# A change to a kernel

A Trainium2 kernel in Tile. Each change is traced through the code before it is run; then its result is given, and at the end why.

## The inputs

From the reference program:

~~~python
D_MODEL = 1024
BATCH = 1
SEQ = 2048
DEPTH = 1
PLE_DIM = 256
ROPE_THETA = 10000.0
RMS_EPS = 1e-6
Q_BLOCK = 128
D_MIX = D_MODEL
DIFF_WIDTH = D_MIX // 2
DIFF_HEADS = 4
DIFF_HD = DIFF_WIDTH // (2 * DIFF_HEADS)
MLA_WIDTH = D_MIX - DIFF_WIDTH
MLA_HEADS = 8
MLA_NOPE = 64
MLA_ROPE = 32
MLA_V = MLA_WIDTH // MLA_HEADS
MLA_Q_LORA = 384
MLA_KV_LORA = 128
SPLIT_SIZES = (DIFF_WIDTH, DIFF_WIDTH, DIFF_WIDTH, DIFF_WIDTH,
               MLA_Q_LORA, MLA_KV_LORA, MLA_ROPE, MLA_WIDTH)
D_IN = sum(SPLIT_SIZES)
kernel_name = "hymba_diffattn_mla_parallel_heads"
_drawn_inputs = setup_inputs
def setup_inputs(seed: int = 0) -> dict:
    key = jax.random.key(seed)
    ks = jax.random.split(key, 16)
    nrm = jax.random.normal
    f32 = jnp.float32
    x = nrm(ks[0], (BATCH, SEQ, D_MODEL), f32)
    p = nrm(ks[1], (DEPTH, BATCH, SEQ, PLE_DIM), f32)
    offset = jax.random.randint(ks[2], (BATCH, 1), 0, 1024, dtype=jnp.int32)
    positions = (offset + jnp.arange(SEQ, dtype=jnp.int32)[None, :]).astype(jnp.int32)
    norm_g = 1.0 + 0.02 * nrm(ks[3], (DEPTH, D_MODEL), f32)
    w_in = nrm(ks[4], (DEPTH, D_MODEL, D_IN), f32) * D_MODEL ** -0.5
    diff_lambda = 0.1 * nrm(ks[5], (DEPTH, 4, DIFF_HD), f32)
    diff_subln_g = 1.0 + 0.02 * nrm(ks[6], (DEPTH, 2 * DIFF_HD), f32)
    mla_q_norm_g = 1.0 + 0.02 * nrm(ks[7], (DEPTH, MLA_Q_LORA), f32)
    w_uq = nrm(ks[8], (DEPTH, MLA_Q_LORA, MLA_HEADS * (MLA_NOPE + MLA_ROPE)), f32) * MLA_Q_LORA ** -0.5
    mla_kv_norm_g = 1.0 + 0.02 * nrm(ks[9], (DEPTH, MLA_KV_LORA), f32)
    w_ukv = nrm(ks[10], (DEPTH, MLA_KV_LORA, MLA_HEADS * (MLA_NOPE + MLA_V)), f32) * MLA_KV_LORA ** -0.5
    w_out = nrm(ks[11], (DEPTH, D_MIX, D_MODEL), f32) * D_MIX ** -0.5
    w_ple = nrm(ks[12], (DEPTH, PLE_DIM, D_MODEL), f32) * PLE_DIM ** -0.5
    w_ple_gate = nrm(ks[13], (DEPTH, D_MODEL, D_MODEL), f32) * D_MODEL ** -0.5
    final_norm_g = 1.0 + 0.02 * nrm(ks[14], (D_MODEL,), f32)
    return {"x": x, "p": p, "positions": positions, "norm_g": norm_g, "w_in": w_in,
            "diff_lambda": diff_lambda, "diff_subln_g": diff_subln_g,
            "mla_q_norm_g": mla_q_norm_g, "w_uq": w_uq, "mla_kv_norm_g": mla_kv_norm_g,
            "w_ukv": w_ukv, "w_out": w_out, "w_ple": w_ple, "w_ple_gate": w_ple_gate,
            "final_norm_g": final_norm_g}
def setup_inputs(seed=0):
    import zlib
    import numpy as np
    out = dict(_drawn_inputs(seed))
    spreads = {}
    factors = {'norm_g': 4.945,
     'diff_lambda': 3.1,
     'diff_subln_g': 8.0,
     'mla_q_norm_g': 8.0,
     'mla_kv_norm_g': 8.0,
     'final_norm_g': 2.873}
    for name, (base, spread) in spreads.items():
        noise = np.random.default_rng([zlib.crc32(name.encode()), seed]).standard_normal(out[name].shape)
        drawn = base * np.exp(spread * noise) if base else spread * noise
        out[name] = __import__('jax').numpy.asarray(drawn.astype(out[name].dtype))
    for name, factor in factors.items():
        out[name] = (out[name] * factor).astype(out[name].dtype)
    return out
~~~

## The kernel

This version passes the check below. Parts that the changes do not touch are left out, as marked.

~~~python
from contextlib import ExitStack
from functools import partial
import concourse.bass as bass
import concourse.tile as tile
from concourse import mybir
from concourse._compat import with_exitstack
F32 = mybir.dt.float32
F32R = mybir.dt.float32r
BF16 = mybir.dt.bfloat16
I32 = mybir.dt.int32
AF = mybir.ActivationFunctionType
ALU = mybir.AluOpType
AX = mybir.AxisListType
PSUM = bass.MemoryType.PSUM
DRAM = bass.MemoryType.DRAM
P = 128
S = 2048
D = 1024
KT = D // P
NB = S // P
NT = S // 512
EPS = 1e-6
LAM_INIT = 0.2
TWO_PI = 6.283185307179586
# ... lines 25 to 27 left out
MAGIC = 12582912.0
PI_LO = 3.1415925
MARGIN = 20
RHO = 0.95
SLACK = 0.8
QB = 3
HE = 6
WN = 6
PES = 4
PEL = (3,)
SUB = 3
LAG = 3
GAP = 2
DROP = 3
TAIL = 2
def merge(a, b):
# ... lines 44 to 46 left out
    while i < len(a) or j < len(b):
        if j >= len(b) or (i < len(a) and fa + a[i][0] / ta <= fb + b[j][0] / tb):
            fa += a[i][0] / ta
            a[i][1]()
            i += 1
        else:
            fb += b[j][0] / tb
            b[j][1]()
            j += 1
@with_exitstack
def tile_hymba(ctx, tc, a, out):
    nc = tc.nc
    V, A, G, T = nc.vector, nc.scalar, nc.gpsimd, nc.tensor
    dram = ctx.enter_context(tc.tile_pool(name="dram", bufs=1, space=DRAM))
    def scratch(name, shape, dt=F32):
        return dram.tile(shape, dt, name=name)
# ... lines 63 to 74 left out
    const = ctx.enter_context(tc.tile_pool(name="const", bufs=1))
    ident = const.tile([P, P], F32, name="ident")
    norm_g = const.tile([P, KT], F32, name="norm_g")
    nc.sync.dma_start(out=norm_g, in_=a["norm_g"])
    qg = const.tile([P, 3], F32, name="qg")
    kg = const.tile([P, 1], F32, name="kg")
    ident_b = const.tile([P, P], BF16, name="ident_b")
    mask_b = const.tile([P, P], BF16, name="mask_b")
    ones = const.tile([P, 1], F32, name="ones")
    V.memset(ones, 1.0)
    half = const.tile([P, NB], F32, name="half")
    V.memset(half, -0.5)
    hpi = const.tile([P, 1], F32, name="hpi")
    V.memset(hpi, TWO_PI / 4)
    r_all = const.tile([P, NB], F32, name="r_all")
    neglam = const.tile([P, 1], F32, name="neglam")
    sg = const.tile([P, P], F32, name="sg")
    def rsqrt_mean(dst, ss, n, w):
        V.tensor_scalar(dst, ss, scalar1=1.0 / n, scalar2=EPS, op0=ALU.mult, op1=ALU.add)
        G.tensor_tensor(dst, dst, half[:, :w], op=ALU.pow)
    def split_ps(hi, lo, ps):
        A.copy(hi, ps)
        V.tensor_sub(lo, ps, hi.bitcast(F32))
    xpool = ctx.enter_context(tc.tile_pool(name="xpool", bufs=6))
    KV = {}
    def load_pair(pr):
        def keys(t):
            if t == 0:
                KV[pr] = [xpool.tile([P, 2, NT, 512], F32R, name="kall", tag="big") for _ in range(2)]
            for e in range(2):
                for i in range(2):
                    x = KV[pr][e][:, i, t]
                    nc.sync.dma_start(out=x[0:64].bitcast(F32), in_=k_s[pr][t][i, 64 * e:64 * e + 64])
                    nc.sync.dma_start(out=x[64:97 - i].bitcast(F32), in_=kr_s[t][i, 0:33 - i])
        def vals(t):
            if t == 0:
                v = xpool.tile([P, NT, 4, 2, 130], F32R, name="vall", tag="vbig", bufs=2)
                KV[pr].append(v)
                G.memset(v[:, :, :, :, 128:130].bitcast(F32), 1.0)
            v = KV[pr][2]
            for j in range(4):
                nc.sync.dma_start(out=v[:, t, j, :, 0:128].bitcast(F32),
                                  in_=v_s[t][j, :, 2 * pr * P:2 * (pr + 1) * P].rearrange("p (e d) -> p e d", d=P))
        return [lambda t=t: keys(t) for t in range(NT)], [lambda t=t: vals(t) for t in range(NT)]
    def keys_of(pr, e, c):
        return KV[pr][e][:, 0, c], KV[pr][e][:, 1, c]
    QH = {}
    QL = {}
    mrow = const.tile([P, 512], BF16, name="mrow")
    V.memset(mrow[:, :384], 0.0)
    home = {}
    def load_q(pr, t, tiles=None):
        for e in range(2):
            if tiles is None:
                qh, ql = (home["sb"].tile([P, 512], F32R, name=f"Q{x}", tag=f"Q{x}{e}", bufs=QB) for x in "HL")
            else:
                qh, ql = tiles[:, e, 0], tiles[:, e, 1]
            QH[pr, t, e], QL[pr, t, e] = qh, ql
            hf, r0 = (2 * pr + e) // 4, (2 * pr + e) % 4 * 32
            for i, x in enumerate((qh, ql)):
                nc.sync.dma_start(out=x[0:64].bitcast(F32), in_=q_s[pr][t][i, 64 * e:64 * e + 64])
                nc.sync.dma_start(out=x[64:96].bitcast(F32), in_=qr_s[t][i, hf, r0:r0 + 32])
    def prep(pr, t):
        box = {}
        def rmax(e, j, c):
            if (e, j, c) == (e, 0, 0):
                box[e] = home["sb"].tile([P, 4, 4], F32, name="mx", tag="mx", bufs=2)
            q = QH[pr, t, e][0:96, j * P:(j + 1) * P]
            w = 512 if c < t else (j + 1) * P
            pm = home["ps"].tile([P, 512], F32, name="pm", tag=home["tag"])
            T.matmul(pm[:, :w], lhsT=q, rhs=keys_of(pr, e, c)[0][0:96, :w], start=True, stop=True)
            if c < t:
                V.reduce_max(box[e][:, j, c:c + 1], pm, axis=AX.X)
            else:
                V.tensor_tensor_reduce(out=pm[:, :w], in0=pm[:, :w], in1=mrow[:, 512 - w:], scale=1.0,
                                       scalar=-3.0e38, op0=ALU.add, op1=ALU.max,
                                       accum_out=box[e][:, j, c:c + 1])
        def row(e):
            m4 = box[e][:, :, 0]
            if t > 0:
                m4 = home["sb"].tile([P, 4], F32, name="m4", tag="m4", bufs=2)
                V.reduce_max(m4, box[e][:, :, :t + 1], axis=AX.X)
            pm = home["ps"].tile([P, 512], F32, name="pm4", tag=home["tag"])
            T.transpose(pm[:4, :P], m4, ident)
            mr = home["row"]([4, P], F32R, name="mr")
            A.mul(mr, pm[:4, :P], -1.0)
            for j in range(4):
                nc.sync.dma_start(out=QH[pr, t, e][96:97, j * P:(j + 1) * P].bitcast(F32),
                                  in_=mr[j:j + 1, :].bitcast(F32))
        return [[(0.23, 0.7 if c < t else 0.3 + 0.13 * j, lambda e=e, j=j, c=c: rmax(e, j, c)) for j in range(4)
                 for c in range(t + 1)] + [(0.11, 0.1, lambda e=e: row(e))] for e in range(2)]
    with ExitStack() as c1:
        first = c1.enter_context(ExitStack())
        raw = first.enter_context(tc.tile_pool(name="p1raw", bufs=3))
        tab = first.enter_context(tc.tile_pool(name="p1t", bufs=1))
        sm = first.enter_context(tc.tile_pool(name="p1s", bufs=1))
        trig = c1.enter_context(tc.tile_pool(name="p1c", bufs=1, side="right"))
        cosn = trig.tile([P, NB, 16], F32, name="cosn")
        sinn = trig.tile([P, NB, 16], F32, name="sinn")
        wpool = c1.enter_context(tc.tile_pool(name="p1w", bufs=10, side="right"))
        ev = c1.enter_context(tc.tile_pool(name="p1ev", bufs=7, side="right"))
        ps = c1.enter_context(tc.tile_pool(name="p1ps", bufs=5, space=PSUM))
        pst = c1.enter_context(tc.tile_pool(name="p1pst", bufs=3, space=PSUM))
# ... lines 178 to 180 left out
        def load_x(t, k):
            if k == 0:
                tg = dict(tag="big") if t < 3 else dict(tag="vbig", bufs=2)
                xh[t] = xpool.tile([P, KT, 512], F32R, name=f"xh{t}", **tg)
                xl[t] = xpool.tile([P, KT, 512], F32R, name=f"xl{t}", **tg)
            xr = (raw if t > 0 else ev).tile([P, 512], F32, name="xr", tag="raw" if t > 0 else "e")
            nc.sync.dma_start(out=xr, in_=a["xT"][k * P:(k + 1) * P, t * 512:(t + 1) * 512])
            A.mul(xh[t][:, k], xr, norm_g[:, k:k + 1])
            if k == 0:
                sq[t] = tab.tile([P, 512], F32, name="sq", tag="sq")
                A.activation(sq[t], xr, AF.Square)
            else:
                s1 = ev.tile([P, 512], F32, name="s1", tag="e")
# ... lines 194 to 197 left out
        def load_w(c0, w, also=None):
            hs, ls_ = [], []
            for k in range(KT):
                if also is not None:
                    load_x(also, k)
                wr = raw.tile([P, 512], F32, name="wr", tag="raw")
                nc.sync.dma_start(out=wr[:, :w], in_=a["w_in"][k * P:(k + 1) * P, c0:c0 + w])
                h = wpool.tile([P, 512], F32R, name="wh", tag="wh")
                l = wpool.tile([P, 512], F32R, name="wl", tag="wl")
                V.tensor_copy(h[:, :w], wr[:, :w])
                V.tensor_sub(l[:, :w], wr[:, :w], h[:, :w].bitcast(F32))
                hs.append(h)
                ls_.append(l)
            return hs, ls_
        def mm_s(b, wh, wl, w):
            t, o = b // 4, (b % 4) * P
            pt = ps.tile([P, 512], F32, name="ps")
            for k in range(KT):
                h, l = xh[t][:, k, o:o + P], xl[t][:, k, o:o + P]
                T.matmul(pt[:, :w], lhsT=h, rhs=wh[k][:, :w], start=(k == 0), stop=False)
                T.matmul(pt[:, :w], lhsT=h, rhs=wl[k][:, :w], start=False, stop=False)
                T.matmul(pt[:, :w], lhsT=l, rhs=wh[k][:, :w], start=False, stop=(k == KT - 1))
            return pt
        def norms(t):
            pn = pst.tile([P, 512], F32, name="pn", tag="tp")
            for j in range(4):
                T.matmul(pn[:, j:j + 1], lhsT=sq[t][:, j * P:(j + 1) * P], rhs=ones, start=True, stop=True)
            rt = r_all[:, 4 * t:4 * t + 4]
            rsqrt_mean(rt, pn[:, 0:4], D, 4)
        inv = sm.tile([P, 2], F32, name="inv", bufs=1)
        inv16 = sm.tile([P, 16], F32, name="inv16", bufs=1)
        pin = sm.tile([P, NB], I32, name="pin", bufs=1)
        pf = sm.tile([P, NB], F32, name="pf", bufs=1)
        def sincos(ang, cos, sin, shape):
            n = tab.tile(shape, F32, name="sc_n", tag="te", bufs=7)
            r = tab.tile(shape, F32, name="sc_r", tag="te", bufs=7)
            V.tensor_scalar(n, ang, scalar1=1.0 / TWO_PI, scalar2=MAGIC, op0=ALU.mult, op1=ALU.add)
            V.tensor_scalar_add(n, n, -MAGIC)
            V.scalar_tensor_tensor(r, n, -C1, ang, op0=ALU.mult, op1=ALU.add)
            V.scalar_tensor_tensor(r, n, -C2, r, op0=ALU.mult, op1=ALU.add)
            V.scalar_tensor_tensor(r, n, -C3, r, op0=ALU.mult, op1=ALU.add)
            V.tensor_scalar(r, r, scalar1=-PI_LO, scalar2=PI_LO, op0=ALU.max, op1=ALU.min)
            A.activation(n, r, AF.Abs)
            A.activation(sin, r, AF.Sin)
            A.activation(cos, n, AF.Sin, scale=-1.0, bias=hpi)
        def tables():
            mraw = ev.tile([P, P], F32, name="mraw", tag="e")
            nc.sync.dma_start(out=mraw, in_=a["c_mask"])
            V.tensor_copy(mask_b, mraw)
            V.tensor_copy(mrow[:, 384:], mraw)
            ld = ev.tile([P, 4, 64], F32, name="ld", tag="e")
            nc.sync.dma_start(out=ld, in_=a["diff_lambda"].partition_broadcast(P))
            lp = ev.tile([P, 2, 64], F32, name="lp", tag="e")
            V.tensor_mul(lp, ld[:, 0::2, :], ld[:, 1::2, :])
            ls = sm.tile([P, 2], F32, name="ls", bufs=1)
            V.reduce_sum(ls, lp, axis=AX.X)
            A.activation(ls, ls, AF.Exp)
            V.tensor_sub(neglam, ls[:, 1:2], ls[:, 0:1])
            V.tensor_scalar_add(neglam, neglam, -LAM_INIT)
            rtp = pst.tile([P, 512], F32, name="rtp", tag="tp")
            T.transpose(rtp[:NB, :P], r_all, ident)
            rT = ev.tile([NB, P], F32, name="rT", tag="e")
            V.tensor_copy(rT, rtp[:NB, :P])
            nc.sync.dma_start(out=rr_s, in_=rT)
            nc.sync.dma_start(out=inv, in_=a["c_inv"])
            for c in range(S // 256):
                sl = slice(c * 256, (c + 1) * 256)
                pi = tab.tile([P, 256], I32, name="pi", tag="te", bufs=7)
                nc.sync.dma_start(out=pi, in_=a["pos_row"][sl].partition_broadcast(P))
                rb = tab.tile([P, 256], F32, name="rb", tag="te", bufs=7)
                nc.sync.dma_start(out=rb, in_=rr_s[2 * c:2 * c + 2, :].rearrange("b p -> (b p)").partition_broadcast(P))
                ang = tab.tile([P, 256], F32, name="ang", tag="te", bufs=7)
                V.tensor_copy(ang, pi)
                V.tensor_scalar_mul(ang, ang, inv[:, 0:1])
                tcos = tab.tile([P, 256], F32, name="tcos", tag="te", bufs=7)
                tsin = tab.tile([P, 256], F32, name="tsin", tag="te", bufs=7)
                sincos(ang, tcos, tsin, [P, 256])
                V.tensor_mul(tcos, tcos, rb)
                V.scalar_tensor_tensor(tsin, tsin, inv[:, 1:2], rb, op0=ALU.mult, op1=ALU.mult)
                o = slice(c % 2 * 256, c % 2 * 256 + 256)
                nc.sync.dma_start(out=tab_s[c // 2][0][:, o], in_=tcos)
                nc.sync.dma_start(out=tab_s[c // 2][1][:, o], in_=tsin)
            nc.sync.dma_start(out=pin, in_=a["pos_col"])
            V.tensor_copy(pf, pin)
            nc.sync.dma_start(out=inv16, in_=a["c_inv16"].partition_broadcast(P))
            angn = tab.tile([P, NB, 16], F32, name="angn", tag="te", bufs=7)
            for b in range(NB):
                V.tensor_scalar_mul(angn[:, b], inv16, pf[:, b:b + 1])
            sincos(angn, cosn, sinn, [P, NB, 16])
        warm = sm.tile([P, 1], F32, name="warm", bufs=1)
        A.activation(warm, ones, AF.Silu)
        wg = load_w(1536, 512, also=0)
        nc.sync.dma_start(out=ident, in_=a["c_ident"])
        nc.sync.dma_start(out=qg, in_=a["qg"])
        nc.sync.dma_start(out=kg, in_=a["kg"])
        V.tensor_copy(ident_b, ident)
        def gate_evac(b, pt, c0, w, g0):
            gt = ev.tile([P, 512], F32, name="gt", tag="e")
            A.activation(gt[:, :w], pt[:, c0:c0 + w], AF.Silu, scale=r_all[:, b:b + 1])
            nc.sync.dma_start(out=gate_s[b][:, g0:g0 + w], in_=gt[:, :w])
        for b in range(NB):
            if b == 3 * NB // 4:
                wn = load_w(1024, 512)
            pt = mm_s(b, *wg, 512)
            if b % 4 == 0:
                norms(b // 4)
            gate_evac(b, pt, 0, 512, 0)
            t = b // 4 + 1
            if t < NT:
                for k in range(2):
                    load_x(t, b % 4 * 2 + k)
        wg, wn = wn, load_w(0, 512)
        tables()
        for b in range(NB):
            pt = mm_s(b, *wg, 512)
            vt = ev.tile([P, 512], F32, name="vt", tag="e")
            A.mul(vt, pt, r_all[:, b:b + 1])
            nc.sync.dma_start(out=dv_s[b // 4][(b % 4) * P:(b % 4 + 1) * P, :], in_=vt)
        for m in range(2):
            wg, wn = wn, (load_w(512, 512) if m == 0 else load_w(2560, 272))
            for t in range(NT):
                tcos = tab.tile([P, 512], F32, name="tcos2", tag="tc")
                tsin = tab.tile([P, 512], F32, name="tsin2", tag="ts")
                nc.sync.dma_start(out=tcos, in_=tab_s[t][0])
                nc.sync.dma_start(out=tsin, in_=tab_s[t][1])
                for g in range(4):
                    pt = ps.tile([P, 512], F32, name="ps")
                    for k in range(KT):
                        h, l = wg[0][k][:, g * P:(g + 1) * P], wg[1][k][:, g * P:(g + 1) * P]
                        T.matmul(pt, lhsT=h, rhs=xh[t][:, k], start=(k == 0), stop=False)
                        T.matmul(pt, lhsT=h, rhs=xl[t][:, k], start=False, stop=False)
                        T.matmul(pt, lhsT=l, rhs=xh[t][:, k], start=False, stop=(k == KT - 1))
                    t1 = ev.tile([P, 512], F32, name="t1", tag="e")
                    t2 = ev.tile([P, 512], F32, name="t2", tag="e")
                    V.tensor_mul(t1, pt, tcos)
                    for q in range(4):
                        V.tensor_mul(t2[32 * (q ^ 1):32 * (q ^ 1) + 32], pt[32 * q:32 * q + 32],
                                     tsin[32 * q:32 * q + 32])
                    G.tensor_add(t1, t1, t2)
                    th = ev.tile([P, 512], F32R, name="th", tag="e")
                    tl = ev.tile([P, 512], F32R, name="tl", tag="e")
                    A.copy(th, t1)
                    G.tensor_sub(tl, t1, th.bitcast(F32))
                    for i, x in enumerate((th, tl)):
                        nc.sync.dma_start(out=dq_s[m][t][i, g], in_=x.bitcast(F32))
        wg, wn = wn, load_w(2832, 272)
        krn = [tab.tile([P, 8, 32], F32, name="krn", tag="te", bufs=7) for _ in range(2)]
        for b in range(NB):
            pt = mm_s(b, *wg, 272)
            gate_evac(b, pt, 32, 240, 512)
            kx = tab.tile([P, 32], F32, name="kx", tag="kx", bufs=2)
            A.mul(kx, pt[:, 0:32], r_all[:, b:b + 1])
            kt2 = tab.tile([P, 32], F32, name="kt2", tag="kt2", bufs=2)
            V.tensor_mul(krn[b // 8][:, b % 8, 0:16], kx[:, 0:16], cosn[:, b])
            V.tensor_mul(krn[b // 8][:, b % 8, 16:32], kx[:, 16:32], cosn[:, b])
            V.tensor_mul(kt2[:, 0:16], kx[:, 16:32], sinn[:, b])
            V.tensor_mul(kt2[:, 16:32], kx[:, 0:16], sinn[:, b])
            V.tensor_sub(krn[b // 8][:, b % 8, 0:16], krn[b // 8][:, b % 8, 0:16], kt2[:, 0:16])
            V.tensor_add(krn[b // 8][:, b % 8, 16:32], krn[b // 8][:, b % 8, 16:32], kt2[:, 16:32])
        wg, wn = wn, load_w(2048, 512)
        def k_turn(t):
            tp = pst.tile([P, 512], F32, name="tpk", tag="tp")
            for j in range(4):
                T.transpose(tp[:32, j * P:(j + 1) * P], krn[t // 2][:, t % 2 * 4 + j], ident)
            kh = ev.tile([33, 512], F32R, name="krh", tag="e")
            kl = ev.tile([32, 512], F32R, name="krl", tag="e")
            V.memset(kh[32:33].bitcast(F32), 1.0)
            split_ps(kh[0:32], kl, tp[:32])
            nc.sync.dma_start(out=kr_s[t][0], in_=kh.bitcast(F32))
            nc.sync.dma_start(out=kr_s[t][1, 0:32], in_=kl.bitcast(F32))
        for b in range(NB):
            pt = mm_s(b, *wg, 272)
            gate_evac(b, pt, 0, 272, 752)
            if b < NT:
                k_turn(b)
        urt = [[wpool.tile([P, 2, 256], F32R, name="ur", tag=tg) for _ in range(2)] for tg in ("wh", "wl")]
        urh, url = ([x[k // 2][:, k % 2] for k in range(3)] for x in urt)
        for k in range(3):
            wr = raw.tile([P, 512], F32, name="wr2", tag="raw")
            nc.sync.dma_start(out=wr[:, :256], in_=a["w_uq"][k * P:(k + 1) * P, 512:768])
            A.mul(urh[k], wr[:, :256], qg[:, k:k + 1])
            V.scalar_tensor_tensor(url[k], wr[:, :256], qg[:, k:k + 1], urh[k].bitcast(F32), op0=ALU.mult,
                                   op1=ALU.subtract)
        first.close()
        upw = c1.enter_context(tc.tile_pool(name="p1u", bufs=1))
        uqh = upw.tile([P, 3, 512], F32R, name="uqh")
        uql = upw.tile([P, 3, 512], F32R, name="uql")
        uk = [[upw.tile([P, 512], F32R, name=f"uk{v}{i}") for i in range(2)] for v in range(2)]
        def load_up(src, g, hi, lo):
            wst = ev.tile([P, 512], F32, name="wst", tag="e")
            nc.sync.dma_start(out=wst, in_=src)
            A.mul(hi, wst, g)
            V.scalar_tensor_tensor(lo, wst, g, hi.bitcast(F32), op0=ALU.mult, op1=ALU.subtract)
# ... lines 391 to 396 left out
        def latent(b):
            pt = mm_s(b, *wn, 512)
            cx = cxs[b] = ev.tile([P, 512], F32, name="cx", tag="e")
            A.mul(cx, pt, r_all[:, b:b + 1])
            s2 = ev.tile([P, 2], F32, name="s2", tag="s2", bufs=4)
            A.activation(pt[:, :384], cx[:, :384], AF.Square, accum_out=s2[:, 0:1])
            A.activation(pt[:, 384:], cx[:, 384:], AF.Square, accum_out=s2[:, 1:2])
            V.tensor_scalar(s2[:, 0:1], s2[:, 0:1], scalar1=1.0 / 384, scalar2=EPS, op0=ALU.mult, op1=ALU.add)
            V.tensor_scalar(s2[:, 1:2], s2[:, 1:2], scalar1=1.0 / 128, scalar2=EPS, op0=ALU.mult, op1=ALU.add)
            G.tensor_tensor(s2, s2, half[:, :2], op=ALU.pow)
            V.tensor_scalar_mul(cx[:, :384], cx[:, :384], s2[:, 0:1])
            V.tensor_scalar_mul(cx[:, 384:], cx[:, 384:], s2[:, 1:2])
        def turn(b):
            t, cx = b // 4, cxs[b]
            if b % 4 == 0:
                cT[t] = xpool.tile([P, 2, 4, 512], F32R, name=f"cT{t}", tag="big")
            tp = pst.tile([P, 4, P], F32, name="tpc", tag="tp")
            for j in range(4):
                T.transpose(tp[:, j], cx[:, j * P:(j + 1) * P], ident)
            o = (b % 4) * P
            split_ps(cT[t][:, 0, :, o:o + P], cT[t][:, 1, :, o:o + P], tp)
        def q_rotary(b):
            t, j = b // 4, b % 4
            pt = ps.tile([P, 512], F32, name="ps")
            for k in range(3):
                h, l = cT[t][:, 0, k, j * P:(j + 1) * P], cT[t][:, 1, k, j * P:(j + 1) * P]
                T.matmul(pt[:, :256], lhsT=h, rhs=urh[k], start=(k == 0), stop=False)
                T.matmul(pt[:, :256], lhsT=h, rhs=url[k], start=False, stop=False)
                T.matmul(pt[:, :256], lhsT=l, rhs=urh[k], start=False, stop=(k == 2))
            pv = pt[:, :256].rearrange("p (h d) -> p h d", d=32)
            qn = ev.tile([P, 256], F32, name="qn", tag="e")
            qv = qn.rearrange("p (h d) -> p h d", d=32)
            cb = cosn[:, b:b + 1, :].broadcast_to([P, 8, 16])
            sn = sinn[:, b:b + 1, :].broadcast_to([P, 8, 16])
            qt2 = ev.tile([P, 8, 32], F32, name="qt2", tag="e")
            V.tensor_mul(qv[:, :, 0:16], pv[:, :, 0:16], cb)
            V.tensor_mul(qv[:, :, 16:32], pv[:, :, 16:32], cb)
            V.tensor_mul(qt2[:, :, 0:16], pv[:, :, 16:32], sn)
            V.tensor_mul(qt2[:, :, 16:32], pv[:, :, 0:16], sn)
            V.tensor_sub(qv[:, :, 0:16], qv[:, :, 0:16], qt2[:, :, 0:16])
            V.tensor_add(qv[:, :, 16:32], qv[:, :, 16:32], qt2[:, :, 16:32])
            qns[b] = qn
        def q_turn(b):
            t, j, qn = b // 4, b % 4, qns.pop(b)
            tp = pst.tile([P, 2, P], F32, name="tpq", tag="tp")
            for hf in range(2):
                T.transpose(tp[:, hf], qn[:, hf * P:(hf + 1) * P], ident)
            qh = ev.tile([P, 2, P], F32R, name="qrh", tag="e")
            ql = ev.tile([P, 2, P], F32R, name="qrl", tag="e")
            split_ps(qh, ql, tp)
            for i, x in enumerate((qh, ql)):
                nc.sync.dma_start(out=qr_s[t][i, :, :, j * P:(j + 1) * P].rearrange("f p s -> p f s"), in_=x.bitcast(F32))
        box = []
        pair0 = load_pair(0)
        home.update(sb=upw, ps=pst, tag="tp", row=partial(ev.tile, tag="e"))
        maxes = []
        def stage():
            if not box:
                box.append(xpool.tile([P, 4, 2, 512], F32R, name="stage", tag="big"))
            box.append(None)
            return box[0][:, len(box) % 4]
        def up(t):
            c = cT[t]
            def keys(pr):
                pk = ps.tile([P, 512], F32, name="ps")
                wh, wl = (x[:, pr * P:(pr + 1) * P] for x in uk[0])
                T.matmul(pk, lhsT=wh, rhs=c[:, 0, 3], start=True, stop=False)
                T.matmul(pk, lhsT=wh, rhs=c[:, 1, 3], start=False, stop=False)
                T.matmul(pk, lhsT=wl, rhs=c[:, 0, 3], start=False, stop=True)
                put(pk, k_s[pr][t])
            def queries(pr):
                pq = ps.tile([P, 512], F32, name="ps")
                for k in range(3):
                    wh, wl = (x[:, k, pr * P:(pr + 1) * P] for x in (uqh, uql))
                    T.matmul(pq, lhsT=wh, rhs=c[:, 0, k], start=(k == 0), stop=False)
                    T.matmul(pq, lhsT=wh, rhs=c[:, 1, k], start=False, stop=False)
                    T.matmul(pq, lhsT=wl, rhs=c[:, 0, k], start=False, stop=(k == 2))
                put(pq, q_s[pr][t])
            def put(src, to):
                x = stage()
                split_ps(x[:, 0], x[:, 1], src)
                nc.sync.dma_start(out=to.rearrange("i p s -> p i s"), in_=x.bitcast(F32))
            def values(j):
                pv = ps.tile([P, 512], F32, name="ps")
                ch, cl = c[:, 0, 3, j * P:(j + 1) * P], c[:, 1, 3, j * P:(j + 1) * P]
                T.matmul(pv, lhsT=ch, rhs=uk[1][0], start=True, stop=False)
                T.matmul(pv, lhsT=ch, rhs=uk[1][1], start=False, stop=False)
                T.matmul(pv, lhsT=cl, rhs=uk[1][0], start=False, stop=True)
                x = stage().rearrange("p i s -> p (i s)").rearrange("p (h i d) -> p h i d", i=2, d=64)
                pvv = pv.rearrange("p (h d) -> p h d", d=64)
                split_ps(x[:, :, 1], x[:, :, 0], pvv)
                nc.sync.dma_start(out=v_s[t][j], in_=x.rearrange("p h i d -> p (h i d)").bitcast(F32))
            return [lambda pr=pr, f=f: f(pr) for pr in range(4) for f in (keys, queries, values)]
        turned, fresh, ups = 0, [], []
        for b in range(NB + 3):
            n = min(b, NB, max(0, 2 * (b - 3)))
            if b < NB:
                latent(b)
            for x in sorted(qns):
                q_turn(x)
            for x in fresh:
                q_rotary(x)
            fresh = list(range(turned, n))
            for x in fresh:
                turn(x)
            n_up = 3 if b >= 8 else 0
            for f in ups[:n_up]:
                f()
            if b in (12, 16):
                pair0[0].pop(0)()
            if b == NB:
                q0 = xpool.tile([P, 2, 2, 2, 512], F32R, name="q0", tag="vbig", bufs=2)
                for t in range(2):
                    load_q(0, t, q0[:, t])
                    maxes += [f for x in prep(0, t) for _, _, f in x]
                pair0[1].pop(0)()
                pair0[1].pop(0)()
            ups = ups[n_up:] + [f for t in range(turned // 4, n // 4) for f in up(t)]
            turned = n
        for i, f in enumerate(ups):
            f()
            for g in maxes[:2]:
                g()
            maxes = maxes[2:]
            if len(ups) - 1 - i == 12:
                pair0[0].pop(0)()
                pair0[1].pop(0)()
            if len(ups) - 1 - i == 9:
                pair0[0].pop(0)()
        for g in maxes:
            g()
        pair0[1].pop(0)()
    heads = {}
    def load_head(h):
        ts = list(range(NT)) if h % 2 == 0 else list(reversed(range(NT)))
        hd = heads[h] = {}
        def begin():
            for t in ts:
                tg = dict(tag="vbig", bufs=2) if h % 2 == 1 and t >= 2 else dict(tag="big")
                hd[t] = xpool.tile([P, 7, 512], F32R, name="hd", **tg)
        def one(t, m, i):
            for j in range(2 + i * 2):
                nc.sync.dma_start(out=hd[t][64 * (j % 2):64 * (j % 2) + 64, 3 * m + i + j // 2].bitcast(F32),
                                  in_=dq_s[i][t][j // 2 if i == 1 else j, h, m * 64:(m + 1) * 64, :])
        def val(t):
            nc.sync.dma_start(out=hd[t][:, 6].bitcast(F32).rearrange("p (j d) -> p j d", d=P),
                              in_=dv_s[t][:, h * P:(h + 1) * P].rearrange("(j p) d -> p j d", p=P))
        tasks = [(0, begin)] + [(0.5, lambda t=t, m=m, i=i: one(t, m, i)) for m in range(2) for i in range(2) for t in ts]
        return tasks + [(0.1, lambda t=t: val(t)) for t in ts]
    SC_M = 96.0 ** -0.5
    with ExitStack() as c2:
        wp = c2.enter_context(tc.tile_pool(name="p2k", bufs=1, reuse_waits="tile"))
        sb = c2.enter_context(tc.tile_pool(name="p2s", bufs=2, reuse_waits="tile"))
        ps_m = c2.enter_context(tc.tile_pool(name="p2psm", bufs=3, space=PSUM, reuse_waits="tile"))
        ps_s = c2.enter_context(tc.tile_pool(name="p2pss", bufs=3, space=PSUM, reuse_waits="tile"))
        ps_o = c2.enter_context(tc.tile_pool(name="p2pso", bufs=1, space=PSUM, reuse_waits="tile"))
        home.update(sb=sb, ps=ps_m, tag="m", row=partial(sb.tile, tag="mr", bufs=4))
        s3 = c2.enter_context(tc.tile_pool(name="p2s3", bufs=6, reuse_waits="tile"))
        waiting = []
        def defer(n, f, who):
            waiting.append([n, f, who])
        def tick():
            for x in waiting:
                x[0] -= 1
            while waiting and min(x[0] for x in waiting) <= 0:
                i = next(i for i, x in enumerate(waiting) if x[0] <= 0)
                waiting.pop(i)[1]()
        sel = wp.tile([P, 65], F32, name="sel")
        V.memset(sel[:, 0:64], 0.0)
        V.memset(sel[:, 64:65], 1.0)
        selh = wp.tile([P, 65], F32R, name="selh")
        V.tensor_copy(selh, sel)
        class Run:
            def __init__(self, pr, t, e):
                self.pr, self.t, self.e, self.n = pr, t, e, 4 * (t + 1)
                self.p = {}
            def by_pe(self, kc):
                return kc >= 2 and kc < 4 * self.t and kc % PES in PEL
            def where(self, kc):
                c, j = kc // 4, kc % 4
                return c, j, j * P if c == self.t else 0
            def scores(self, kc):
                pr, t, e = self.pr, self.t, self.e
                qh, ql = QH[pr, t, e], QL[pr, t, e]
                pt = ps_s.tile([P, 512], F32, name="pst")
                ph = s3.tile([P, 512], F32R, name="ph", tag="ph", bufs=LAG + GAP + 2)
                c, j, o = self.where(kc)
# ... lines 584 to 593 left out
                if kc == 0:
                    self.acc = sb.tile([P, 512], F32, name="acc", tag="acc")
# ... lines 596 to 599 left out
                elif not self.by_pe(kc):
                    eng = V if (pr, t) == (3, 3) and kc % TAIL == TAIL - 1 else G
                    eng.tensor_add(self.acc[:, o:], ph[:, o:].bitcast(F32), self.acc[:, o:])
            def error(self, kc, pt, ph, o):
                pl = s3.tile([P, 512], F32R, name="pl", tag="pl")
                self.p[kc] = ph, pl
                V.tensor_sub(pl[:, o:], pt[:, o:], ph[:, o:].bitcast(F32))
            def av(self, kc):
                if kc == 0:
                    self.po = ps_o.tile([P, 512], F32, name="po", tag="po")
                    self.po2 = ps_o.tile([P, 512], F32, name="po2", tag="po2")
                ph, pl = self.p.pop(kc)
                c, j, o = self.where(kc)
                vv = KV[self.pr][2][:, c, j, self.e]
                T.matmul(self.po[:, o:], lhsT=vv[:, 0:128], rhs=ph[:, o:], start=(kc == 0), stop=(kc == self.n - 1))
                T.matmul(self.po2[:65, o:], lhsT=vv[:, 64:129], rhs=pl[:, o:], start=(kc == 0), stop=False)
                if self.by_pe(kc):
                    T.matmul(self.po2[:65, o:], lhsT=selh, rhs=ph[:, o:], start=False, stop=False)
            def gather(self):
                T.matmul(self.po2[:65], lhsT=sel, rhs=self.acc, start=False, stop=True)
                ot = self.ot = sb.tile([P, 512], F32, name="ot", tag="ot", bufs=1)
                u = sb.tile([64, 512], F32, name="u", tag="u", bufs=1)
                A.copy(ot[:65], self.po2[:65])
                A.copy(u, self.po[64:128])
                defer(1, lambda: V.tensor_add(ot[0:64], self.po[0:64], ot[0:64]), self)
                defer(2, lambda: G.tensor_add(ot[0:64], ot[0:64], u), self)
            def store(self):
                while any(x[2] is self for x in waiting):
                    tick()
                pz = ps_m.tile([P, 4, P], F32, name="pz", tag="m")
                for j in range(4):
                    T.transpose(pz[:, j, 0:65], self.ot[0:65, j * P:(j + 1) * P], ident[0:65, 0:65])
                rs = sb.tile([P, 4, 1], F32, name="rs", tag="rs")
                V.reciprocal(rs, pz[:, :, 64:65])
                zt = sb.tile([P, 4, 64], F32, name="zt", tag="zt", bufs=1)
                V.tensor_mul(zt, pz[:, :, 0:64], rs.broadcast_to([P, 4, 64]))
                h0 = (2 * self.pr + self.e) * 64
                nc.sync.dma_start(out=zm_s[self.t][:, h0:h0 + 64].rearrange("(j p) d -> p j d", p=P), in_=zt)
        def stream(runs):
# ... lines 639 to 641 left out
            for i, (r, kc) in enumerate(seq):
                if kc == 0:
                    first = i
                at = i + LAG if first == 0 else max(i + LAG, first + LAG + GAP + kc // 2)
                when.setdefault(at, []).append(i)
            main, start, late, i = [], [], {}, 0
            while i < len(seq) or any(x >= i for x in when) or any(x >= i for x in late):
                if i < len(seq):
                    r, kc = seq[i]
                    w = 1 - r.where(kc)[2] / 512
                    if kc == 0:
                        start.append(len(main))
                    main.append((0.7 * w, 0.6 * w, lambda r=r, kc=kc: r.scores(kc)))
                for x in when.get(i, ()):
                    r, kc = seq[x]
                    w = 1 - r.where(kc)[2] / 512
                    main.append((0.47 * w, 0, lambda r=r, kc=kc: r.av(kc)))
                    if kc == r.n - 1:
                        main.append((0.9, 0.7, r.gather))
                        late[i + DROP] = r
                if i in late:
                    main.append((0.4, 0.6, late[i].store))
                i += 1
            assert len(late) == len(runs)
# ... lines 666 to 669 left out
        for i, (pr, t) in enumerate(steps):
            early = start[max(0, 2 * (i - QB + 1))]
            if i > 1:
                loads.append((early, lambda pr=pr, t=t: load_q(pr, t)))
            if t == 0 and pr > 0:
                ks, vs = load_pair(pr)
                loads += [(start[8 * pr - 5 + n], f) for n, f in enumerate(ks)]
                loads += [(start[8 * pr - 4 + n] + 4, f) for n, f in enumerate(vs)]
            for e, x in enumerate(prep(pr, t) if i > 1 else ()):
                side += [(2 * i + e, max(0, 2 * (i - QB + 1) + 1), y) for y in x]
        place = [0] * len(side)
# ... lines 681 to 701 left out
    def mix(b, zg, gt):
        t, o = b // 4, (b % 4) * P
        nc.sync.dma_start(out=zg[:, 0:512], in_=zd_s[b // 2][b % 2 * P:(b % 2 + 1) * P, :])
        nc.sync.dma_start(out=zg[:, 512:1024], in_=zm_s[t][o:o + P, :])
        nc.sync.dma_start(out=gt, in_=gate_s[b])
        for g in range(2):
            G.tensor_mul(zg[:, g * 512:(g + 1) * 512], zg[:, g * 512:(g + 1) * 512], gt[:, g * 512:(g + 1) * 512])
    SC_D = 64.0 ** -0.5
    with ExitStack() as c3:
        sm = c3.enter_context(tc.tile_pool(name="p3m", bufs=4, reuse_waits="tile"))
        sb = c3.enter_context(tc.tile_pool(name="p3s", bufs=2, reuse_waits="tile"))
        s3 = c3.enter_context(tc.tile_pool(name="p3s3", bufs=3, reuse_waits="tile"))
        pp = c3.enter_context(tc.tile_pool(name="p3p", bufs=1, reuse_waits="tile"))
        ps_s = c3.enter_context(tc.tile_pool(name="p3pss", bufs=3, space=PSUM, reuse_waits="tile"))
        ps_t = c3.enter_context(tc.tile_pool(name="p3pst", bufs=1, space=PSUM, reuse_waits="tile"))
        ps_o = c3.enter_context(tc.tile_pool(name="p3pso", bufs=1, space=PSUM, reuse_waits="tile"))
# ... lines 718 to 720 left out
        def load_out():
            tasks = []
            def piece(n):
                k, c = n // 4, n % 4
                if n % 8 == 0:
                    wt[k // 2] = xpool.tile([P, 2, 2, D], F32R, name="wo", tag="big")
                w = wt[k // 2]
                sl = slice(c * 256, (c + 1) * 256)
                ws = sb.tile([P, 256], F32, name="ws", tag="ws", bufs=3)
                nc.sync.dma_start(out=ws, in_=a["w_out"][k * P:(k + 1) * P, sl])
                A.copy(w[:, k % 2, 0, sl], ws)
                V.tensor_sub(w[:, k % 2, 1, sl], ws, w[:, k % 2, 0, sl].bitcast(F32))
            return [(0.3, lambda n=n: piece(n)) for n in range(4 * KT)]
        probs = {}
        def block(h, b):
# ... lines 736 to 740 left out
            def unit(m, u):
                hd = heads[h]
                if m == 0 and u == 0:
                    st["s"] = sm.tile([P, 2, 2], F32, name="ssum", tag="ssum", bufs=4)
                if u == 0:
                    st[m] = pp.tile([P, S], F32, name="pb", tag=f"pb{m}", bufs=(6 if m == 0 else 2))
                    st["x", m] = sm.tile([P, 2], F32, name="mxd", tag="mxd", bufs=4)
                pu = ps_s.tile([P, 1024], F32, name="pu")
# ... lines 749 to 761 left out
            def expo(m):
                mx, ssum = st["x", m], st["s"]
                nm = sm.tile([P, 1], F32, name="nm", tag="nm", bufs=4)
                if nu == 2:
                    V.tensor_scalar(nm, mx[:, 0:1], scalar1=mx[:, 1:2], scalar2=-SC_D, op0=ALU.max, op1=ALU.mult)
                else:
                    V.tensor_scalar_mul(nm, mx[:, 0:1], -SC_D)
                for u in range(nu):
# ... lines 770 to 774 left out
            def combine():
                ssum = st["s"]
                rc = sm.tile([P, 2], F32, name="rc", tag="rc", bufs=8)
                V.reciprocal(rc, ssum[:, :, 0])
                cc = sm.tile([P, 1], F32, name="cc", tag="cc", bufs=4)
                V.scalar_tensor_tensor(cc, ssum[:, 0, 0:1], rc[:, 1:2], neglam, op0=ALU.mult, op1=ALU.mult)
                for c in range(nu):
                    sl = slice(c * 1024, min(n, (c + 1) * 1024))
                    V.scalar_tensor_tensor(st[0][:, sl], st[1][:, sl], cc, st[0][:, sl], op0=ALU.mult, op1=ALU.add)
                probs[h, b] = st[0], rc[:, 0:1]
            for m in range(2):
                for u in range(nu):
                    w = min(1024, n - u * 1024)
                    tasks.append((w / 512 * 0.45, lambda m=m, u=u: unit(m, u)))
                tasks.append((0.3, lambda m=m: expo(m)))
            tasks.append((0, combine))
            return tasks
        def weigh(h, g):
# ... lines 793 to 795 left out
            def turn(u):
                if u == 0:
                    st["po"] = ps_o.tile([P, 256], F32, name="pod")
                    st["p"] = [probs[h, 2 * g + j] for j in range(2)]
                tp = ps_t.tile([P, 2, 256], F32, name="tpa", tag="tpa")
                ah = s3.tile([P, 2, 256], F32, name="ah", tag="ah")
                st[u] = ah
                for i in range(2):
                    kc = 2 * u + i
                    for j in range(2):
                        if kc <= 2 * g + j:
                            T.transpose(tp[:, i, j * P:(j + 1) * P], st["p"][j][0][:, kc * P:(kc + 1) * P], ident)
                if u < g:
                    A.copy(ah, tp)
                else:
                    A.copy(ah[:, 0], tp[:, 0])
                    A.copy(ah[:, 1, P:], tp[:, 1, P:])
            def mul(u):
                for i in range(2):
                    kc = 2 * u + i
                    vv = heads[h][kc // 4][:, 6, (kc % 4) * P:(kc % 4 + 1) * P].bitcast(F32)
                    o = P if kc == nk - 1 else 0
                    T.matmul(st["po"][:, o:], lhsT=vv, rhs=st[u][:, i, o:], start=(kc == 0),
                             stop=(kc == nk - 1))
            def finish():
                ot = sb.tile([P, 256], F32, name="otd", tag="otd", bufs=1)
                A.copy(ot, st["po"])
                pz = ps_t.tile([P, 2, 256], F32, name="pzd", tag="tpa")[:, 0]
                s4 = sb.tile([P, 2], F32, name="s4", tag="s4")
                junk = sb.tile([P, P], F32, name="junkd", tag="junkd", bufs=1)
                for j in range(2):
                    T.transpose(pz[:, j * P:(j + 1) * P], ot[:, j * P:(j + 1) * P], ident)
                zo = sb.tile([P, 256], F32, name="zo", tag="otd", bufs=1)
# ... lines 829 to 832 left out
                zt = sb.tile([P, 2, P], F32, name="ztd", tag="ztd", bufs=1)
# ... lines 834 to 838 left out
            for u in range(g + 2):
                if u <= g:
                    tasks.append((0.45, lambda u=u: turn(u)))
                if u > 0:
                    tasks.append((0.86, lambda u=u: mul(u - 1)))
            tasks.append((0.1, finish))
            return tasks
        order = [(h, g if h % 2 == 0 else NB // 2 - 1 - g) for h in range(4) for g in range(NB // 2)]
        blocks = [(h, 2 * g + j) for h, g in order for j in range(2)]
        LEAD = 3
# ... lines 849 to 851 left out
        for i, (h, g) in enumerate(order):
            if i % 8 == 0 and h < 3:
                pending = load_head(h + 1)
            if h == 3:
                pending, wload = pending + wload[:WN], wload[WN:]
            n = -(-len(pending) // max(1, HE - i % 8)) if h < 3 else len(pending)
            ld, pending = pending[:n], pending[n:]
            nxt = [x for y in blocks[LEAD + 2 * i:LEAD + 2 * i + 2] for x in block(*y)]
            if i == len(order) - 2:
                mixed = xpool.tile([P, 2, D], F32, name="mixed", tag="vbig", bufs=2)
                mix(NB - 1, mixed[:, 0], mixed[:, 1])
            both = []
            merge([(c, lambda x=(c, f): both.append(x)) for c, f in weigh(h, g)],
                  [(c, lambda x=(c, f): both.append(x)) for c, f in ld])
            merge(both, nxt)
    with ExitStack() as c4:
        rg = c4.enter_context(tc.tile_pool(name="p4g", bufs=2, reuse_waits="tile"))
        sb = c4.enter_context(tc.tile_pool(name="p4s", bufs=2, reuse_waits="tile"))
        rp = c4.enter_context(tc.tile_pool(name="p4r", bufs=1, reuse_waits="tile"))
        wp = c4.enter_context(tc.tile_pool(name="p4w", bufs=1, reuse_waits="tile"))
        ps = c4.enter_context(tc.tile_pool(name="p4ps", bufs=3, space=PSUM, reuse_waits="tile"))
        pst = c4.enter_context(tc.tile_pool(name="p4pst", bufs=2, space=PSUM, reuse_waits="tile"))
        wo = [[wt[k // 2][:, k % 2, i] for k in range(KT)] for i in range(2)]
        turned = xpool.tile([P, 2, KT, P], F32R, name="turned", tag="vbig", bufs=2)
        wg, wl = [[], []], [[], []]
        for k in range(KT):
            if k % 2 == 0:
                tg = dict(tag="vbig", bufs=2) if k >= 4 else dict(tag="big")
                w = xpool.tile([P, 2, 2, D], F32R, name="wg", **tg)
            for i in range(2):
                wg[i].append(w[:, k % 2, i])
        for i in range(2):
            for k in range(2):
                wl[i].append(wp.tile([P, D], F32R, name=f"wl{i}{k}"))
        def load_split(hi, lo, src, kts):
            for k in range(kts):
                wr = rg.tile([P, D], F32, name="wr4", tag="sg4")
                for sl in (slice(0, 512), slice(512, 1024)):
                    nc.sync.dma_start(out=wr[:, sl], in_=src[k * P:(k + 1) * P, sl])
                    A.copy(hi[k][:, sl], wr[:, sl])
                    V.tensor_sub(lo[k][:, sl], wr[:, sl], hi[k][:, sl].bitcast(F32))
        fg = wp.tile([P, D], F32, name="fg")
        def transpose_split(src, nm, bufs, to=None):
            hi, lo = to or [rp.tile([P, KT, P], F32R, name=nm + x, tag=nm + x, bufs=bufs) for x in "hl"]
            for g in range(2):
                tp = pst.tile([P, 4, P], F32, name="tp4", tag="tp4")
                for j in range(4):
                    k = g * 4 + j
                    T.transpose(tp[:, j], src[:, k * P:(k + 1) * P], ident)
                split_ps(hi[:, g * 4:g * 4 + 4], lo[:, g * 4:g * 4 + 4], tp)
            return hi, lo
        def product(pt, xh_, xl_, wh, wl, kts, nc_=2):
            for c in range(nc_):
                sl = slice(c * D // nc_, (c + 1) * D // nc_)
                for k in range(kts):
                    T.matmul(pt[:, sl], lhsT=xh_[:, k], rhs=wh[k][:, sl], start=(k == 0), stop=False)
                    T.matmul(pt[:, sl], lhsT=xh_[:, k], rhs=wl[k][:, sl], start=False, stop=False)
                    T.matmul(pt[:, sl], lhsT=xl_[:, k], rhs=wh[k][:, sl], start=False, stop=(k == kts - 1))
        st = {}
        def load_mix(b):
            if b == NB - 1:
                zg = mixed[:, 0]
            else:
                zg = sb.tile([P, D], F32, name="zg", tag="zg")
                mix(b, zg, sb.tile([P, D], F32, name="gt4", tag="gt4", bufs=1))
            xr = sb.tile([P, D], F32, name="xr4", tag="xr4")
            nc.sync.dma_start(out=xr, in_=a["x"][b * P:(b + 1) * P, :])
            pr = sb.tile([P, 2, P], F32, name="pr4", tag="pr4", bufs=1)
            nc.sync.dma_start(out=pr, in_=a["pT"][:, b * P:(b + 1) * P].rearrange("(k p) s -> p k s", p=P))
            ph = rp.tile([P, 2, P], F32R, name="ph4", tag="ph4")
            pl = rp.tile([P, 2, P], F32R, name="pl4", tag="pl4")
# ... lines 923 to 927 left out
        load_split(*wl, a["w_ple"], 2)
        load_split(*wg, a["w_gate"], KT)
        nc.sync.dma_start(out=fg, in_=a["final_g"].partition_broadcast(P))
        for b in reversed(range(NB)):
# ... lines 932 to 934 left out
            p1 = ps.tile([P, D], F32, name="p1", tag="p4")
# ... lines 936 to 941 left out
            p3 = ps.tile([P, D], F32, name="p3", tag="p4")
            product(p3, ph, pl, *wl, 2)
            hh, hl = transpose_split(xr, "ht4", 1)
            p2 = ps.tile([P, D], F32, name="p2", tag="p4")
            parts = 2 if b > 0 else 4
            product(p2, hh, hl, *wg, KT, parts)
            sg4 = rg.tile([P, D], F32, name="sg4", tag="sg4")
            s4 = sb.tile([P, 4], F32, name="s44", tag="s44")
# ... lines 950 to 963 left out
def kernel(x, p, positions, norm_g, w_in, diff_lambda, diff_subln_g, mla_q_norm_g, w_uq,
# ... lines 965 to 1000 left out
    aps = {k[3:]: nc.dram_tensor(k, v.shape, mybir.dt.from_np(v.dtype), kind="ExternalInput").ap()
           for k, v in arrays.items()}
    o = nc.dram_tensor("out", (S, D), F32, kind="ExternalOutput").ap()
# ... lines 1004 to 1008 left out
~~~

## The check

Each version is built for the chip and then run in the instruction-level simulator with its race detector on. The run must end, and the outputs must be finite and agree with the reference within bounds. A version can fail by a data race, a semaphore race, a deadlock, NaN or inf, wrong values, a read of memory that it has not written, or a refusal by the build. The simulator fills memory that was never written with NaN and refuses most reads of bytes that still belong to an earlier tile. Tile gives a tile its slot at its first write; tiles of one tag take their slots in the order in which the code first writes them, while other ready work may be reordered; a deadlock over slots is found when the kernel is built. The race detector takes semaphore waits and drains, with what follows from them, as order. Queue order serves between TensorE's matmuls and transposes, except in the row-tile case below; on another engine it does not order a compute instruction's write after an earlier compute instruction's read, whatever the distance. It also counts as data races, when nothing orders them, two engines on one PSUM bank and 32-partition quadrant, reads included; two matmuls from different row tiles of one tiling mode into one bank and quadrant; and two Pool instructions in which different Q7 cores both read or both write the same 16 partitions, the cores being counted from each operand's start partition. A wait on an engine's compute instruction covers its earlier compute instructions. Most reads of SBUF or PSUM bytes last written under another tensor's name are refused, padding included.

## Change 1, to the kernel above

~~~diff
--- before.py
+++ after.py
@@ -499,7 +499,7 @@
             fresh = list(range(turned, n))
             for x in fresh:
                 turn(x)
-            n_up = 3 if b >= 8 else 0
+            n_up = 4 if b >= 8 else 0
             for f in ups[:n_up]:
                 f()
             if b in (12, 16):
~~~

### Trace

1. The diff has one hunk. `n_up = 3 if b >= 8 else 0` becomes 4, so each trip from b=8 calls four entries of `ups`. It touches the timing of `keys`/`queries`/`values`, their `ps` tiles and `stage()` quarters (`xpool` tag "big"), and the length of `ups` left for the drain loop. That length decides when `pair0` pops run.

2. How does `n` advance? With `n = min(b, NB, max(0, 2 * (b - 3)))`: b=0..3 gives 0, b=4 gives 2, b=5 gives 4, b=6 gives 6, b=7 gives 7, b=8 gives 8, then n=b up to 16, and 16 at b=17 and 18. `ups` gains 12 entries (four pr times three functions) whenever n//4 steps: at b=5 (t=0), 8 (t=1), 12 (t=2) and 16 (t=3). Each addition comes after that trip's calls.

3. Old count, after each trip: b=8: 12-3+12=21; b=11: 12; b=12: 9+12=21; b=15: 12; b=16: 9+12=21; b=17: 18; b=18: 15. The drain loop starts with 15, so `len(ups) - 1 - i` runs from 14 to 0 and meets both 12 (i=2) and 9 (i=5).

4. New count: b=8: 12-4+12=20; b=9: 16; b=10: 12; b=11: 8; b=12: 4+12=16; b=13: 12; b=14: 8; b=15: 4; b=16: 0+12=12; b=17: 8; b=18: 4. The drain loop starts with 4, and `len(ups) - 1 - i` takes 3, 2, 1, 0.

5. Do the earlier tasks still find their operands? up(0) runs at b=8..10, up(1) at b=11..13, up(2) at b=14..16, and up(3) from b=17. cT[3] is complete after turn(15) at b=16. `keys(0)` of pair 0 at b=12 reads k_s[0][0], written at b=8. `keys(1)` at b=16 reads k_s[0][1], written at b=11. `load_q(0, t, ...)` for t=0,1 likewise follows its stores. This part closes on program order, which Tile turns into waits.

6. Can the "big" slots deadlock? xh/xl 0..2 fill six. cT[0] enters at b=4 after latent(3), cT[1] at b=6, `stage` at b=8 after latent(7), cT[2] at b=9, and the two `kall` tiles at b=12 after latent(11), which ended the use of xh[2] and xl[2]. cT[3] at b=13 needs cT[0], whose up tasks now end at b=10, one trip earlier than before, and whose last q_rotary, of block 3, is at b=6. No cycle arises. `stage()` still indexes `len(box) % 4` with one append per task, so its quarters rotate as before.

7. Which `pair0` loads still happen? `load_pair` returns four key loaders and four value loaders. `if b in (12, 16): pair0[0].pop(0)()` runs keys(0) and keys(1). At b==NB two `pair0[1].pop(0)()` run vals(0) and vals(1). In the drain loop, `if len(ups) - 1 - i == 12` should run keys(2) and vals(2), and `== 9` should run keys(3). By step 4 neither value occurs. The last `pair0[1].pop(0)()` after the loop now runs vals(2). So keys(2), keys(3) and vals(3) are never called. The pops raise no error, since the lists are longer than needed.

8. Are those bytes read? `prep(0, t)` for t=0,1 in `maxes` reads only c<=1, which is loaded. In phase two `if i > 1: loads.append(... load_q(pr, t))` and `prep(pr, t) if i > 1` handle the later steps. The `start[8 * pr - 5 + n]` indexing, eight runs per pair, puts (0,2) and (0,3) among them. For t=2, `rmax` runs `T.matmul(pm[:, :w], ..., rhs=keys_of(pr, e, c)[0][0:96, :w])` with c=2, reading KV[0][e][:, 0, 2]. The only printed writer is `keys(2)`, and `if t == 0 and pr > 0` excludes pair 0 from reloading. The `steps` line is left out, but nothing printed could fill these bytes.

9. What do those bytes hold? The `kall` tiles took slots of the "big" tag, previously xh[2] and xl[2] by step 6. Columns of t=2 and t=3 still hold bytes last written under the earlier tile's name. A read of them is refused rather than yielding NaN. For `v`, G.memset covers only columns 128:130, so `vv[:, 0:128]` at c=3 is stale as well, and is reached later.

10. Does any ordering fault come earlier? Nothing on a new engine or bank is introduced; `ps` tiles keep the same tag and engines. The spare `maxes` are drained by `for g in maxes: g()`, so no maximum is lost.

11. Weighing: the missing loads are certain on every schedule and are first met by the pair-0 matmuls on key chunk 2. No race or deadlock precedes them. The forecast is a refused read of bytes that still belong to an earlier tile.

Verdict before the run: it reads memory that it has not written, or goes out of bounds (chance of passing: 2 in 100).

### Result

The version read memory that it had not written, or went out of bounds.

~~~text
RuntimeError: Attempt to read data for sbuf tensor kall_5367 (id: 670) accessed memory that's potentially conflicting with
  - cT0_4529 (line 412, id: 608)
~~~

## Trying a fix

Step 7 found the fault: `keys(2)`, `keys(3)` and `vals(3)` never run, so `kall_5367` (id 670) lacks chunks. Its bytes belonged to `cT0_4529` (line 412, id 608), not step 9's `xh[2]`. Both tests must match counts that the four-entry drain reaches.

~~~diff
--- before.py
+++ after.py
@@ -519,8 +519,8 @@
                 g()
             maxes = maxes[2:]
-            if len(ups) - 1 - i == 12:
+            if len(ups) - 1 - i == 3:
                 pair0[0].pop(0)()
                 pair0[1].pop(0)()
-            if len(ups) - 1 - i == 9:
+            if len(ups) - 1 - i == 2:
                 pair0[0].pop(0)()
         for g in maxes:
~~~

The drain starts with four entries, so 3 and 2 each occur once and all eight loaders run. `up(2)` ended at b=16 and `keys(0)` of `up(3)` ran at b=17, so every key and value load follows its stores; `vals(3)` still comes after the last `values`. The `kall` and `vall` tiles already hold slots, so no allocation is added. A schedule-dependent race hidden by the first refusal is the small remaining risk. Chance of passing: 91 in 100.

The patched version passed the check.

The run confirms that meeting the tests at 3 and 2 is enough; the patched version was not run on a chip. It cures the fault, as all eight pair-0 loaders are called again, and keeps `n_up` at 4. Both tests changed in one run, so neither is proven alone. The two key loads and `vals(2)` now have at most three tasks left after theirs. The literal counts, like `if b in (12, 16):`, still need a recount if `n_up` changes again.

## Why change 1 failed

The rule, that most reads of bytes still belonging to an earlier tile are refused, is the checker's and shows in the message. Before the change, the 15 entries left for the drain loop made both `==` tests true, and so every loader of pair 0 ran. That the first refused read is the one in `rmax`, for pair 0, is likely; the message names no instruction. A chip would be harmed too: by the code, it would use stale bytes of earlier tiles as keys and values (not run).

The trace in hindsight. The forecast was right. Step 7, on the counts of steps 3 and 4, decided it; those counts hold on recount. Step 9 is false in "previously xh[2] and xl[2] by step 6": the `kall` of the message lies over `cT0`. Step 6's "cT[3] at b=13 needs cT[0]" is likely false too: three slots, of `cT0`, `xh[2]` and `xl[2]`, serve two `kall` tiles and `cT[3]`, and a `kall` took the first. Step 8 leaned on the left-out `steps` line for the order of runs; the result settles that nothing unseen fills the chunk. The missing `vals(3)` did not show in the message; in the patched version the last `pair0[1].pop(0)()` reaches it.

To carry over. When a change alters how many queued tasks run per trip, recount the queue at the drain loop and check that every `==` test on its remaining length is still met, so that each load it triggers runs before its reader.
